# A change to a kernel

A Trainium2 kernel in raw Bass. Each change is traced through the code before it is run; then its result is given, and at the end why.

## The inputs

From the reference program:

~~~python
D_MODEL = 1024
BATCH = 1
SEQ = 512
DEPTH = 1
CHUNK = 128
N_SGU_GROUPS = 8
SGU_WIDTH = D_MODEL
SGU_GROUP_DIM = SGU_WIDTH // N_SGU_GROUPS
N_HEADS = 8
HEAD_DIM = 128
ATTN_WIDTH = N_HEADS * HEAD_DIM
Q_BLOCK = 128
D_FF = -(-8 * D_MODEL // (3 * 256)) * 256
EPS = 1e-6
_IN_SIZES = (SGU_WIDTH, SGU_WIDTH, ATTN_WIDTH, ATTN_WIDTH, ATTN_WIDTH, D_MODEL, D_MODEL, N_HEADS)
IN_WIDTH = sum(_IN_SIZES)
IN_SPLITS = tuple(int(s) for s in np.cumsum(_IN_SIZES)[:-1])
SC_WIDTH = D_MODEL // 4
SC_GROUPS = 4
SC_KERNEL = 3
SB_HEAD_DIM = 64
SB_HEADS = (D_MODEL // 4) // SB_HEAD_DIM
SB_WIDTH = SB_HEADS * SB_HEAD_DIM
SB_BLOCK = 128
SSM_INNER = D_MODEL // 2
SSM_HEAD_DIM = 64
SSM_HEADS = SSM_INNER // SSM_HEAD_DIM
SSM_GROUPS = 2
SSM_STATE = 64
SSM_CONV = 4
SSM_CHUNK = 256
SSM_CONV_DIM = SSM_INNER + 2 * SSM_GROUPS * SSM_STATE
N_BRANCH = 3
FFN_HIDDEN = -(-8 * D_MODEL // (3 * 256)) * 256
NORM_EPS = 1e-6
N_MOD = 6
IN_PROJ = sum(PROJ_SIZES)
def setup_inputs(seed=0):
    out = dict(first_inputs(seed))
    for name, value in second_inputs(seed + 1).items():
        if name != "x":
            out[name + "_2"] = value
    return out
def setup_inputs(seed=0):
    import zlib
    import numpy as np
    out = dict(_drawn_inputs(seed))
    spreads = {}
    factors = {'g_post_mix_2': 3.342,
     'g_pre_ffn_2': 2.841,
     'g_post_ffn_2': 3.59,
     'ssm_conv_b_2': 8.0,
     'ssm_a_log_2': 4.113,
     'ssm_d_2': 7.059,
     'ssm_norm_w_2': 8.0}
    for name, (base, spread) in spreads.items():
        noise = np.random.default_rng([zlib.crc32(name.encode()), seed]).standard_normal(out[name].shape)
        drawn = base * np.exp(spread * noise) if base else spread * noise
        out[name] = __import__('jax').numpy.asarray(drawn.astype(out[name].dtype))
    for name, factor in factors.items():
        out[name] = (out[name] * factor).astype(out[name].dtype)
    return out
~~~

## The kernel

This version passes the check below. Parts that the changes do not touch are left out, as marked.

~~~python
from contextlib import ExitStack
import numpy as np
import concourse.bass as bass
from concourse import mybir
F32 = mybir.dt.float32
F32R = mybir.dt.float32r
ALU = mybir.AluOpType
ACT = mybir.ActivationFunctionType
AX_X = mybir.AxisListType.X
P = 128
TOK = 512
NT = TOK // P
D = 1024
KD = D // P
FF = 2816
KF = FF // P
HEADS = 8
# ... lines 18 to 23 left out
SSM_HD = 64
CONV_K, SHORT_K = 4, 3
PAD = CONV_K
# ... lines 27 to 56 left out
UNITS, FIRST = lay_out_stream()
# ... lines 58 to 62 left out
STILL = Pace()
# ... lines 64 to 72 left out
def build(nc, a, out):
    with ExitStack() as ctx:
        base = 16512
        def at(name, kb, shape, dt=F32):
            return nc.alloc_sbuf_tensor_at(name, shape, dt, offset=base + int(kb * KB))
# ... lines 78 to 88 left out
        A = 96
# ... lines 90 to 109 left out
        act_hi = at("act_hi", A + 0, [P, KF, TOK], F32R)
        act_lo = at("act_lo", A + 44, [P, KF, TOK], F32R)
# ... lines 112 to 114 left out
        sc_lo = at("sc_lo", A + 12, [P, 2, TOK], F32R)
        ssm_hi = at("ssm_hi", A + 16, [P, 4, TOK], F32R)
# ... lines 117 to 123 stand in the diff
        sp_lo = at("sp_lo", A + 40, [P, 1280], F32R)
        conv_tmp = at("conv_tmp", A + 13, [P, TOK])
# ... lines 126 to 136 stand in the diff
        m2_lo = at("m2_lo", A + 56, [P, KD, TOK], F32R)
        sig = at("sig", A + 72, [P, 6, TOK])
        m2_tmp = at("m2_tmp", A + 84, [P, 2, TOK])
        M = 184
        ident_r = at("ident", M, [P, P], F32R)
        ident = ident_r[:].bitcast(F32)
        ones = at("ones", M + 0.5, [P, P])
        mask_qk = at("mask_qk", M + 1, [P, P], F32R)
        mask_st = at("mask_st", M + 1.5, [P, P], F32R)
# ... lines 146 to 151 left out
        mod_acc = at("mod_acc", M + 8.5, [P, 2, 512])
# ... lines 153 to 168 left out
        gain_4 = small("gain_4", KD)
        sgu_g = small("sgu_g", KD)
        bias_f = small("bias_f", 1)
        bias_dt = small("bias_dt", 1)
# ... lines 173 to 176 left out
        shift_col = [small(f"shift{n}", KD) for n in (1, 2)]
# ... lines 178 to 180 left out
        d_col = small("d_col", 4)
# ... lines 182 to 198 left out
        nacs_col = small("nacs_col", NT * HEADS)
        assert base + places[0] * KB <= 229344, places
        bank = ctx.enter_context(nc.psum_tensor("bank", [P, 8, 512], F32))
        def sems(*names):
            return [sem(n) for n in names]
# ... lines 204 to 208 left out
        dve_chain, act_chain, pool_chain = sems("dve_chain", "act_chain", "pool_chain")
        consts, small_in, small_2_in, gain_1_in = sems("consts", "small_in", "small_2_in", "gain_1_in")
        x_again, wf_split = sems("x_again", "wf_split")
        x_loaded = sems(*(f"x_loaded{t}" for t in range(NT)))
        y_squared, x_squared, y_root, x_root, ln_root = sems("y_squared", "x_squared", "y_root", "x_root", "ln_root")
        xn_a_ready, xn_b_ready, tr_ready = sems("xn_a_ready", "xn_b_ready", "tr_ready")
        h_hi_done, h_lo_done, stats_done, var_ready = sems("h_hi_done", "h_lo_done", "stats_done", "var_ready")
        gain_in, x_added, stored, sq_shifted = sems("gain_in", "x_added", "stored", "sq_shifted")
        c_ready, mod_zero, mod_b_in, mod_summed = sems("c_ready", "mod_zero", "mod_b_in", "mod_summed")
        mod_w_in = sems("mod_w_in0", "mod_w_in1")
        mod_read, mod_out = sems("mod_read", "mod_out")
        row_mm, row_lin, row_ln, row_ready, rows_turned, cols_ready = sems(
            "row_mm", "row_lin", "row_ln", "row_ready", "rows_turned", "cols_ready")
        rows_split = sem("rows_split")
        score_ready, max_ready, prob_ready, prob_scaled = sems("score_ready", "max_ready", "prob_ready", "prob_scaled")
        pt_ready, pt_copied, pv_done, head_out, gated_b = sems("pt_ready", "pt_copied", "pv_done", "head_out", "gated_b")
        wsp_tr, wsp_done, v_normed, sgu_ready = sems("wsp_tr", "wsp_done", "v_normed", "sgu_ready")
        merged, merged_hi, merged_lo = sems("merged", "merged_hi", "merged_lo")
        act_hi_done, act_lo_done = sems("act_hi_done", "act_lo_done")
        pads_zero, conv_even, conv_odd, silu_x, z_silu = sems("pads_zero", "conv_even", "conv_odd", "silu_x", "z_silu")
# ... lines 229 to 236 stand in the diff
        m2_ready, m2_hi_done, m2_lo_done = sems("m2_ready", "m2_hi_done", "m2_lo_done")
        def wait(eng, s, value):
            if not isinstance(value, int) or value > 0:
                eng.wait_ge(s, value)
        def wait_used(eng, n, pace=STILL):
            if n < 0:
                assert pace is STILL
                return
            kind, value = UNITS[n]["used"]
            if kind == "full":
                wait(eng, acc_full, value + pace.by(4 * pace.rounds))
            else:
                wait(eng, mid_used, value + pace.by(pace.mids))
        def wait_full(eng, n, b, pace=STILL):
            wait(eng, acc_full, UNITS[n]["full"] + b + 1 + pace.by(4 * pace.rounds))
        def wait_emptied(eng, n, b, pace=STILL):
            u = UNITS[n]
            wait(eng, emptied[2 * u["half"] + b], u["round"] + 1 + pace.by(pace.rounds))
        def ktiles(t, k, width):
            return t[:, :].rearrange("p (k c) -> p k c", c=width)[:, 0:k, :]
        class Chain:
            def __init__(self, eng, s):
                self.eng, self.sem, self.count, self.turn, self.each = eng, s, 0, None, 0
            def then(self, ins):
                self.count += 1
                ins.then_inc(self.sem, 1)
                self.wait()
            def wait(self):
                v = self.count if self.turn is None else self.count + self.turn * self.each
                self.eng.wait_ge(self.sem, v)
# ... lines 267 to 272 left out
        n_out, n_up, n_dn = FIRST["out"], FIRST["up"], FIRST["down"]
        n_qk2, n_v2, n_x, n_z, n_sc = (FIRST[s] for s in ("sbqk", "sbv", "xbc", "z", "sc"))
        n_mg, n_out2, n_up2, n_dn2 = FIRST["merge"], FIRST["out2"], FIRST["up2"], FIRST["down2"]
        WIDTH = [TOK - P * j for j in range(NT)]
        START = [sum(WIDTH[:j]) for j in range(NT)]
        ATT_TASKS = [(h, i) for h in range(HEADS) for i in range(NT)]
        SB_TASKS = [(h, j) for h in range(SB_HEADS) for j in reversed(range(NT))]
        SSD_TASKS = [(h, j) for h in range(HEADS) for j in range(NT)]
# ... lines 281 to 445 left out
        def _(gp):
# ... lines 447 to 485 left out
            def mod_pair(pair):
                for which, chunk in enumerate(MOD_PAIRS[pair]):
                    m, col = 2 * pair + which, 512 * chunk
                    acc = mod_acc[:, which, :]
                    wait(gp, mod_read, pair)
                    gp.memset(acc, 0.0).then_inc(mod_zero, 1)
                    gp.wait_ge(mod_zero, m + 1)
                    gp.dma_start(mod_acc[0:1, which, :], a["mod_b_2"][:, col:col + 512]).then_inc(mod_b_in, 16)
                    for k in range(KD):
                        s, step = k % 2, KD * m + k
                        for ahead in ([0, 1] if k == 0 else [k + 1] if k + 1 < KD else []):
                            gp.dma_start(mod_raw[:, ahead % 2, :], mod_w[ahead, :, col:col + 512]).then_inc(mod_w_in[ahead % 2], 16)
                        gp.wait_ge(mod_w_in[s], 16 * (step // 2 + 1))
                        then(gp.tensor_scalar(mod_raw[:, s, :], mod_raw[:, s, :], c_silu[:, k:k + 1], None, ALU.mult))
                        if k == 0:
                            gp.wait_ge(mod_b_in, 16 * (m + 1))
                        ins = gp.tensor_tensor(acc, acc, mod_raw[:, s, :], ALU.add)
                        if k + 1 < KD:
                            then(ins)
                        else:
                            ins.then_inc(mod_summed, 1)
                            gp.wait_ge(mod_summed, m + 1)
# ... lines 508 to 515 left out
            for t in range(NT):
                gp.wait_ge(var_ready, t + 1)
                var = mean_var[:, 2 * t + 1:2 * t + 2]
                then(gp.tensor_scalar(var, var, EPS, None, ALU.add))
                gp.tensor_tensor(inv_rms[:, t:t + 1], var, power[:], ALU.pow).then_inc(ln_root, 1)
# ... lines 521 to 526 stand in the diff
                wait_emptied(gp, n_x + c // 2, 1)
                for k in reversed(range(CONV_K)):
                    o = PAD - (CONV_K - 1) + k
                    x, w = xbc_raw[:, c, o:o + TOK], conv_w[:, 6 * k + c:6 * k + c + 1]
                    if k == CONV_K - 1:
                        then(gp.tensor_scalar(xs_t[:, c, :], x, w, conv_b[:, c:c + 1], ALU.mult, ALU.add))
                        continue
                    then(gp.tensor_scalar(conv_tmp[:], x, w, None, ALU.mult))
                    ins = gp.tensor_tensor(xs_t[:, c, :], xs_t[:, c, :], conv_tmp[:], ALU.add)
                    if k > 0:
                        then(ins)
# ... lines 538 to 547 stand in the diff
            post_norm(2)
            mod_pair(5)
        @block.scalar
        def _(act):
            then = Chain(act, act_chain).then
            def split(n, pace=STILL, part=None):
                if n >= len(UNITS):
                    return
                u = UNITS[n]
                s, size = u["slot"], 512 * u["kt"]
                wait(act, raw_in[s], u["raw"] + pace.by(pace.raw[s]))
                wait_used(act, n - 2, pace)
                cols = slice(0, size) if part is None else slice(size // 2 * part, size // 2 * (part + 1))
                ins = act.copy(w_hi[s][:, cols], raw[s][:, cols])
                if part != 0:
                    ins.then_inc(hi_done, 1)
# ... lines 564 to 570 left out
            def hi_part(c, gain, shift, k, g):
# ... lines 572 to 574 left out
                scale, src, dst = gain[:, k:k + 1], turned(k, g), h_hi[:, k, token_half(g)]
# ... lines 576 to 584 left out
            def post_norm(k, n0, units, xn, gain, shift):
# ... lines 586 to 597 left out
                for what, t in steps(ACT_LAST if k == 3 else ACT_STEPS):
                    if what == "q":
                        square_bank(1, t)
                    elif what == "e":
                        act.wait_ge(y_squared, 8 * k + NT + t + 1)
                        act.wait_ge(sq_shifted, 1)
                        act.activation(rms_y[:, t:t + 1], sq_y[:, NT + t:NT + t + 1], ACT.Sqrt,
                                       bias=sq_y[:, t:t + 1]).then_inc(y_root, 1)
# ... lines 606 to 626 left out
            def take(n, b, dst, pace=STILL, func=ACT.Copy, scale=1.0):
                wait_full(act, n, b, pace)
                act.activation(dst, bank[:, 2 * UNITS[n]["half"] + b, :], func, scale=scale).then_inc(
                    emptied[2 * UNITS[n]["half"] + b], 1)
# ... lines 631 to 683 left out
            with act.Fori(0, 2) as i:
                pace = pair_pace(i)
                for j in range(2):
                    split(n_k + j + 1, pace)
                    dst = k_t[:, bass.ds(4 * i + 2 * j, 1), :]
# ... lines 689 to 734 left out
            for s in range(len(SB_TASKS) + 1):
# ... lines 736 to 747 left out
                if s > 0:
                    w = WIDTH[SB_TASKS[s - 1][1]]
                    act.wait_ge(e_ready, s)
                    wait(act, av_done, s - 2)
                    act.activation(att[:, (s - 1) % 2, 0:w], bank[:, 4 + (s - 1) % 2, 0:w], ACT.Exp).then_inc(att_ready, 1)
# ... lines 753 to 758 left out
            for hp in range(2):
                act.wait_ge(av_done, 8 * (hp + 1))
                act.copy(sb_hi[:, hp, :], bank[:, 6 + hp, :]).then_inc(sb_hi_done, 1)
            act.preload_act_table(ACT.Silu)
            for c in range(6):
                act.wait_ge(conv_odd if c % 2 else conv_even, c // 2 + 1)
                act.activation(xs_t[:, c, :], xs_t[:, c, :], ACT.Silu).then_inc(silu_x, 1)
            for c in range(4):
                wait_emptied(act, n_z + c // 2, c % 2)
# ... lines 768 to 789 stand in the diff
                for f in range(2):
                    take(n, f, sig[:, 2 * g + f, :], pace, ACT.Sigmoid)
            def merged_hi_parts(pair, p, pace):
                for f in range(2):
                    act.wait_ge(m2_ready, 2 * pair + f + 1 + pace.by(2))
                    act.copy(m2_hi[:, bass.ds(2 * p + (2 * pair + f), 1), :].rearrange("p a n -> p (a n)"),
                             m2_tmp[:, f, :]).then_inc(m2_hi_done, 1)
            split(n_mg + 1)
            gate_pair(n_mg, 0, STILL)
            for c in range(2):
                act.wait_ge(short_done, c + 1)
                act.copy(sc_hi[:, c, :], sc_raw[:, 4 + c, PAD:PAD + TOK]).then_inc(sc_hi_done, 1)
# ... lines 802 to 804 left out
            for c in range(4):
                act.wait_ge(y_normed, c + 1)
                act.copy(ssm_hi[:, c, :], y_ssm[:, c, :]).then_inc(ssm_hi_done, 1)
# ... lines 808 to 821 left out
        def _(dve):
            chain = Chain(dve, dve_chain)
            then = chain.then
            def split(n, pace=STILL, part=None):
                if n >= len(UNITS):
                    return
                u = UNITS[n]
                s, size = u["slot"], 512 * u["kt"]
                wait(dve, hi_done, n + 1 + pace.by(pace.units))
                cols = slice(0, size) if part is None else slice(size // 2 * part, size // 2 * (part + 1))
                ins = dve.tensor_tensor(w_lo[s][:, cols], raw[s][:, cols], w_hi[s][:, cols].bitcast(F32), ALU.subtract)
                if part != 0:
                    ins.then_inc(lo_done, 1)
            def take(n, b, dst, pace=STILL):
                wait_full(dve, n, b, pace)
                dve.tensor_copy(dst, bank[:, 2 * UNITS[n]["half"] + b, :]).then_inc(emptied[2 * UNITS[n]["half"] + b], 1)
# ... lines 838 to 842 left out
            def lo_part(c, gain, shift, k, g):
                src, hi, lo = turned(k, g), h_hi[:, k, token_half(g)].bitcast(F32), h_lo[:, k, token_half(g)]
# ... lines 845 to 864 left out
            def post_norm(k, n0, units, old, xn, gain, shift):
# ... lines 866 to 870 left out
                wait(dve, gain_in, 16 * k)
                for j in range(units):
                    split(n0 + j + 1)
                    if k >= 2 and j == 0:
                        mod_gate(k + 2, k, 4 if k == 2 else 6)
# ... lines 876 to 881 stand in the diff
                    split(n0 + units + j + 1)
                for what, t in steps(DVE_LAST if k == 3 else DVE_STEPS):
                    if what == "m":
                        gain_bank(1, t)
                    elif what == "x":
# ... lines 887 to 895 left out
                        for half in range(2):
                            was = strips(old[:, t, HALVES[half]]) if k == 0 else x_part(t, half)
                            dve.scalar_tensor_tensor(x_part(t, half), y_part(k, t, half), inv_rms[:, t:t + 1], was,
                                                     ALU.mult, ALU.add).then_inc(x_added, 1)
# ... lines 900 to 925 left out
            def hidden(n0, which):
                def tile(n, m_hi, m_lo, j, pace):
                    wait_emptied(dve, n, 0, pace)
                    wait_full(dve, n, 1, pace)
                    wait(dve, lo_done, n + 2 + pace.by(pace.units))
                    up = 2 * UNITS[n]["half"] + 1
                    dve.tensor_tensor(bank[:, 4 + j, :], bank[:, up, :], silu_t[:, j, :], ALU.mult).then_inc(emptied[up], 1)
                    dve.wait_ge(act_hi_done, KF * which + (n - n0) + 1 + pace.by(2))
                    dve.tensor_tensor(m_lo, bank[:, 4 + j, :], m_hi.bitcast(F32), ALU.subtract).then_inc(act_lo_done, 1)
# ... lines 935 to 937 left out
                with dve.Fori(0, KF // 2 - 1) as i:
                    pace = pair_pace(i)
                    for j in range(2):
                        n, m = n0 + 2 + j, bass.ds(2 * i + (j + 2), 1)
                        split(n + 1, pace)
# ... lines 943 to 952 stand in the diff
                dve.wait_ge(mod_read, pair + 1)
                dve.tensor_tensor(gain_row[:, 0:512], gain_row[:, 0:512], bank[:, b, :], ALU.mult)
                dve.tensor_tensor(gain_row[:, 512:1024], gain_row[:, 512:1024], bank[:, b + 1, :], ALU.mult).then_inc(mod_out, 1)
            def split_rows(src, dst):
                then(dve.tensor_scalar(dst[:], h_hi[:, 0, :].bitcast(F32), 0.0, None, ALU.mult))
                then(dve.tensor_copy(dst[0:HEADS, :], src))
                dve.tensor_tensor(dst[32:32 + HEADS, :], src, dst[0:HEADS, :].bitcast(F32), ALU.subtract).then_inc(rows_split, 1)
            for what, t in steps(DVE_HEAD):
                if what == "n":
                    dve.wait_ge(x_root, t + 1)
                    for cols, ready in zip(HALVES, (xn_a_ready, xn_b_ready)):
                        dve.tensor_scalar(xn_1[:, t, cols], x_in[:, t, cols], inv_rms[:, t:t + 1], None, ALU.mult).then_inc(ready, 1)
# ... lines 965 to 986 left out
            ra, rb = row_a[0:HEADS, :], row_b[0:HEADS, :]
# ... lines 988 to 1027 left out
            for t in range(NT):
                dve.wait_ge(ln_root, t + 1)
                dve.tensor_scalar(v_sgu[:, t, :], v_sgu[:, t, :], mean_var[:, 2 * t:2 * t + 1], inv_rms[:, t:t + 1],
                                  ALU.subtract, ALU.mult).then_inc(v_normed, 1)
            dve.wait_ge(gated_b, KD)
            for f in range(KD):
# ... lines 1034 to 1037 left out
                wait(dve, merged_hi, f - 1)
                then(dve.scalar_tensor_tensor(
                    m.rearrange("p (c t) -> p c t", t=P), bank[:, 4 + f % 2, :].rearrange("p (c t) -> p c t", t=P),
                    sgu_g[:, f:f + 1], b_sp[:, f, :].unsqueeze(1).broadcast_to([P, NT, P]), ALU.mult, ALU.add))
                wait_emptied(dve, n, f % 2)
                then(dve.tensor_tensor(m, m, u_act[:, f % 2, :], ALU.mult))
                then(dve.scalar_tensor_tensor(m, gates[:, f, :], 1.0, m, ALU.add, ALU.mult))
                dve.tensor_tensor(m, m, q_t[:, f, :], ALU.add).then_inc(merged, 1)
                dve.wait_ge(merged_hi, f + 1)
                dve.scalar_tensor_tensor(mrg_lo[:, f, :], m, 0.5, mrg_hi[:, f, :].bitcast(F32), ALU.mult,
                                         ALU.subtract).then_inc(merged_lo, 1)
# ... lines 1049 to 1055 stand in the diff
                    split(n_qk2 + j + 1)
                if j == 0:
                    wait_full(dve, n_qk2, 1)
                    b = 2 * UNITS[n_qk2]["half"] + 1
# ... lines 1060 to 1074 stand in the diff
            dve.tensor_tensor_scan(rb, rb, rb, 0.0, ALU.add, ALU.bypass).then_inc(row_ready, 1)
            split(n_x + 1)
            dve.wait_ge(pads_zero, 1)
            def convolve(c, k):
                o = PAD - (CONV_K - 1) + k
                x, w, out_c = xbc_raw[:, c, o:o + TOK], conv_w[:, 6 * k + c:6 * k + c + 1], xs_t[:, c, :]
# ... lines 1081 to 1085 left out
                else:
                    dve.scalar_tensor_tensor(out_c, x, w, out_c, ALU.mult, ALU.add).then_inc(conv_even, 1)
            for s in range(len(SB_TASKS) + 2):
# ... lines 1089 to 1103 left out
                for q in SB_QUARTERS[s - 1] if 0 < s <= len(SB_TASKS) else []:
                    m = q // 4
                    if q % 4 == 3:
                        take(n_x + m, 1, xbc_raw[:, 2 * m + 1, PAD:PAD + TOK] if m < 3 else z_t[:, 2 * m - 5, :])
                        split(n_x + m + 2, part=0)
            for hp in range(2):
                dve.wait_ge(sb_hi_done, hp + 1)
                dve.tensor_tensor(sb_lo[:, hp, :], bank[:, 6 + hp, :], sb_hi[:, hp, :].bitcast(F32), ALU.subtract).then_inc(sb_lo_done, 1)
            dve.wait_ge(rows_turned, 1)
            dve.tensor_copy(dt_col[:], bank[:, 5, 0:NT * HEADS])
            dve.tensor_scalar(nacs_col[:], bank[:, 5, NT * HEADS:2 * NT * HEADS], -1.0, None, ALU.mult).then_inc(cols_ready, 1)
            dve.wait_ge(av_done, len(SB_TASKS))
# ... lines 1116 to 1155 stand in the diff
            wait_emptied(dve, n_sc + 1, 1)
            wait_emptied(dve, n_sc + 2, 0)
            wait_emptied(dve, n_sc + 2, 1)
            wait_emptied(dve, n_sc, 0)
            wait_emptied(dve, n_sc, 1)
            for c in range(2):
                p_, o_ = sc_raw[:, 2 + c, :], sc_raw[:, 4 + c, PAD:PAD + TOK]
# ... lines 1163 to 1166 left out
                dve.tensor_tensor(o_, o_, sc_raw[:, c, PAD:PAD + TOK], ALU.mult).then_inc(short_done, 1)
            for c in range(2):
                dve.wait_ge(sc_hi_done, c + 1)
                dve.tensor_tensor(sc_lo[:, c, :], sc_raw[:, 4 + c, PAD:PAD + TOK], sc_hi[:, c, :].bitcast(F32), ALU.subtract).then_inc(sc_lo_done, 1)
            dve.wait_ge(ss_ready, 1)
            dve.tensor_scalar(ms_ssm[:], bank[:, 4, 0:2 * NT], 1.0 / 256, EPS, ALU.mult, ALU.add).then_inc(ms2_ready, 1)
            split(n_mg + 2)
            dve.wait_ge(rr_ready, 1)
# ... lines 1175 to 1181 stand in the diff
                dve.scalar_tensor_tensor(y_ssm[:, c, :], y_ssm[:, c, :], norm_w[:, c:c + 1], bank[:, 4 + c // 2, :],
                                         ALU.mult, ALU.mult).then_inc(y_normed, 1)
            for c in range(4):
                dve.wait_ge(ssm_hi_done, c + 1)
                dve.tensor_tensor(ssm_lo[:, c, :], y_ssm[:, c, :], ssm_hi[:, c, :].bitcast(F32), ALU.subtract).then_inc(ssm_lo_done, 1)
            def merge(n, pair, p, pace):
# ... lines 1188 to 1218 left out
        def _(pe):
# ... lines 1220 to 1231 left out
            def feature_tile(n, f, pace=STILL, ks=range(KD)):
                u = UNITS[n]
                if ks[0] == 0:
                    wait(pe, lo_done, n + 1 + pace.by(pace.units))
                    wait(pe, emptied[2 * u["half"] + f], u["round"] + pace.by(pace.rounds))
                for k in ks:
                    feature_part(n, f, k)
# ... lines 1239 to 1268 left out
            def f_pairs(n0, turns):
                with pe.Fori(0, turns) as i:
                    for j in range(2):
                        for f in range(2):
                            feature_tile(n0 + j, f, pair_pace(i))
# ... lines 1274 to 1301 left out
            def down(n0, which):
                if which == 1:
                    with pe.Fori(0, 2) as c:
                        for j in range(6):
                            u = UNITS[n0 + j]
                            pe.wait_ge(act_lo_done, KF * which + u["k0"] + u["kt"])
                            token_unit(n0 + j, act_hi, act_lo, u["k0"], j == 0, j == 5, down_pace(c))
                    return
                for j in range(10):
# ... lines 1311 to 1316 stand in the diff
                    pe.wait_ge(h_lo_done, 2 * KD * c + KD)
                for t in (2 * g, 2 * g + 1):
# ... lines 1319 to 1325 left out
            def last_pair(n0, x_hi, x_lo, c, xn):
                first = UNITS[n0 - 1]["used"][0] == "full"
                for g in range(2):
                    for n in (n0, n0 + 1):
# ... lines 1330 to 1332 left out
                        wait(pe, lo_done, n + 1)
                        for t in (2 * g, 2 * g + 1):
                            ts = slice(P * t, P * t + P)
                            if n == n0 and first:
                                wait(pe, emptied[t], u["round"])
# ... lines 1338 to 1346 left out
            def narrow():
# ... lines 1348 to 1350 left out
                    ins = pe.matmul(bank[0:40, 4, :], both[:, k, :], h_lo[:, k, :], start=False, stop=k == KD - 1)
                ins.then_inc(row_mm, 1)
# ... lines 1353 to 1359 stand in the diff
                pe.wait_ge(mod_summed, 2 * pair + 2)
                for w in range(2):
                    ins = pe.matmul(bank[:, b + w, :], ones[:], mod_acc[:, w, :], start=True, stop=True)
                ins.then_inc(mod_read, 1)
            def head_row(h):
                return head_sel[:, h:h + 1].to_broadcast([P, P])
# ... lines 1366 to 1414 left out
            for f in range(KD):
                feature_tile(n_u + f // 2, f % 2)
                if f % 2 == 1:
                    pe.wait_ge(v_normed, NT)
                    pe.wait_ge(wsp_done, 2)
                    for g in (f - 1, f):
                        wait(pe, merged, g - 1)
                        for c in range(NT):
                            ins = pe.matmul(bank[:, 4 + g % 2, P * c:P * c + P], v_sgu[:, c, P * g:P * g + P], w_sp_t[:, g, :],
                                            start=True, stop=True)
# ... lines 1425 to 1438 stand in the diff
                wait_emptied(pe, n_qk2 + 1, f)
            for t in range(NT):
                wait_emptied(pe, n_v2, t)
            def eighth(r):
                feature_tile(n_x + r // 8, (r // 4) % 2, ks=range(2 * (r % 4), 2 * (r % 4) + 2))
            for s in range(len(SB_TASKS) + 2):
                if s < len(SB_TASKS):
                    h, j = SB_TASKS[s]
                    rows, w = slice(SSM_HD * (h % 2), SSM_HD * (h % 2) + SSM_HD), WIDTH[j]
                    wait(pe, att_ready, s - 1)
# ... lines 1449 to 1451 left out
                if 1 <= s <= len(SB_TASKS):
# ... lines 1453 to 1460 left out
                    for sp in (sp_hi, sp_lo):
                        ins = pe.matmul(o[:, 0:w], neg_suffix[:], sp[:, START[j]:START[j] + w], start=False, stop=sp is sp_lo,
                                        skip_group_check=True)
# ... lines 1464 to 1466 left out
                if s >= 2:
                    h, j = SB_TASKS[s - 2]
                    pe.wait_ge(att_ready, s - 1)
                    rows = slice(SSM_HD * (h % 2), SSM_HD * (h % 2) + SSM_HD)
# ... lines 1471 to 1488 left out
            for j in range(NT):
                for c in range(4):
                    ins = pe.transpose(bank[:, 4 + j, P * c:P * c + P], xs_t[:, c, P * j:P * j + P], ident[:])
                ins.then_inc(xs_turned, 1)
            for s in range(8):
                g, j = divmod(s, NT)
                rows = slice(SSM_HD * g, SSM_HD * g + SSM_HD)
                if s < 4:
                    pe.wait_ge(xdt_done, s + 1)
                else:
                    pe.wait_ge(cb_done, s - 3)
                pe.matmul(bank[:, 4 + s % 4, 0:WIDTH[j]], xs_t[rows, 4, P * j:P * j + P], xs_t[rows, 5, P * j:TOK],
# ... lines 1501 to 1526 stand in the diff
            def branches(n, pace):
                u = UNITS[n]
                hi, lo = ktiles(w_hi[u["slot"]], 8, 256), ktiles(w_lo[u["slot"]], 8, 256)
                wait(pe, lo_done, n + 1 + pace.by(pace.units))
                for f in range(2):
                    fs = slice(P * f, P * f + P)
                    wait(pe, emptied[2 + f], u["round"] + pace.by(pace.rounds))
# ... lines 1534 to 1540 left out
            for g in range(2):
                for t in range(NT):
                    for c in (2 * g, 2 * g + 1):
                        q = NT * g + t
                        ins = pe.matmul(bank[:, 4, q:q + 1], z_t[:, c, P * t:P * t + P], ones[:, 0:1],
                                        start=(c % 2 == 0), stop=(c % 2 == 1))
            ins.then_inc(ss_ready, 1)
            gate_unit(n_mg + 1, STILL)
            pe.wait_ge(rr_diags, 1)
            for g in range(2):
# ... lines 1551 to 1557 stand in the diff
            pe.wait_ge(ssm_lo_done, 4)
            pe.wait_ge(mod_out, 4)
            branches(n_mg + 3, STILL)
            with pe.Fori(0, 3) as p:
                for g in range(3):
                    gate_unit(n_mg + 4 + g, merge_pace(p))
                branches(n_mg + 7, merge_pace(p))
# ... lines 1565 to 1589 left out
~~~

## The check

Each version is built for the chip and then run in the instruction-level simulator with its race detector on. The run must end, and the outputs must be finite and agree with the reference within bounds. A version can fail by a data race, a semaphore race, a deadlock, NaN or inf, wrong values, a read of memory that it has not written, or a refusal by the build. The simulator fills memory that was never written with NaN and refuses most reads of bytes that still belong to an earlier tile.

## Change 1, to the kernel above

~~~diff
--- before.py
+++ after.py
@@ -117,7 +117,7 @@
         ssm_lo = at("ssm_lo", A + 24, [P, 4, TOK], F32R)
         qk2 = at("qk2", A + 16, [P, 4, TOK])
         v2 = at("v2", A + 24, [P, NT, 256])
-        sc_raw = at("sc_raw", A + 16, [P, 6, TOK + PAD])
+        sc_raw = at("sc_raw", A + 18, [P, 6, TOK + PAD])
         z_t = at("z_t", A + 32, [P, 4, TOK])
         y_ssm = at("y_ssm", A + 40, [P, 4, TOK])
         sp_hi = at("sp_hi", A + 8, [P, 1280], F32R)
@@ -126,11 +126,13 @@
         xs_t = at("xs_t", A + 48, [P, 6, TOK])
         sp_tmp = at("sp_tmp", A + 60, [P, 2, TOK])
         att = at("att", A + 64, [P, 2, TOK])
-        xdt = at("xdt", A + 60, [P, NT, TOK])
+        xdt = at("xdt", A + 60, [P, NT * HEADS, 2 * SSM_HD], F32R)
+        xdt_tmp = at("xdt_tmp", A + 76, [P, NT, TOK])
         xbc_raw = at("xbc_raw", A + 68, [P, 6, TOK + PAD])
-        cb = at("cb", A + 68, [P, 2, 1280])
-        decay = at("decay", A + 78, [P, 2, TOK])
-        g_ssd = at("g_ssd", A + 82, [P, 2, TOK])
+        cb = at("cb", A + 8, [P, 2, 1280])
+        decay = [at(f"decay{j}", A + kb, [P, TOK - P * j]) for j, kb in enumerate((56, 58, 30.5, 59.5))]
+        g_hi = at("g_hi", A + 76, [P, 1280], F32R)
+        g_lo = at("g_lo", A + 81, [P, 1280], F32R)
         a_rows = at("a_rows", A + 86, [P, TOK], F32R)
         rr_diag = at("rr_diag", A + 68, [P, 2 * NT, P])
         m2_hi = at("m2_hi", A + 40, [P, KD, TOK], F32R)
@@ -229,8 +231,10 @@
         z2_ready, ln_done, sp_ready, e_ready, att_ready, av_done, sb_hi_done, sb_lo_done = sems(
             "z2_ready", "ln_done", "sp_ready", "e_ready", "att_ready", "av_done", "sb_hi_done", "sb_lo_done")
         short_done, sc_hi_done, sc_lo_done = sems("short_done", "sc_hi_done", "sc_lo_done")
-        xs_turned, xdt_done, cb_ready, cb_done = sems("xs_turned", "xdt_done", "cb_ready", "cb_done")
-        dec_ready, dec_done, g_ready, ys_done, y_pair = sems("dec_ready", "dec_done", "g_ready", "ys_done", "y_pair")
+        xs_turned, xdt_done, xdt_hi_done, xdt_lo_done, cb_ready, cb_done = sems(
+            "xs_turned", "xdt_done", "xdt_hi_done", "xdt_lo_done", "cb_ready", "cb_done")
+        dec_ready, dec_done, g_ready, g_hi_done, g_lo_done, ys_done, y_head, y_pair = sems(
+            "dec_ready", "dec_done", "g_ready", "g_hi_done", "g_lo_done", "ys_done", "y_head", "y_pair")
         y_gated, sq_done, ss_ready, ms2_ready, rr_ready = sems("y_gated", "sq_done", "ss_ready", "ms2_ready", "rr_ready")
         rr_diags, rr_spread = sems("rr_diags", "rr_spread")
         y_normed, ssm_hi_done, ssm_lo_done = sems("y_normed", "ssm_hi_done", "ssm_lo_done")
@@ -521,6 +525,7 @@
             post_norm(0)
             mod_pair(1)
             mod_pair(2)
+            mod_pair(3)
             post_norm(1)
             gp.wait_ge(pads_zero, 1)
             for c in (1, 3, 5):
@@ -538,10 +543,17 @@
                     else:
                         ins.then_inc(conv_odd, 1)
                         gp.wait_ge(conv_odd, c // 2 + 1)
-            mod_pair(3)
-            for c in range(4):
+            def square_y(c):
                 gp.wait_ge(y_gated, c + 1)
                 gp.tensor_tensor(z_t[:, c, :], y_ssm[:, c, :], y_ssm[:, c, :], ALU.mult).then_inc(sq_done, 1)
+            for s, (h, j) in enumerate(SSD_TASKS):
+                cols = slice(START[j], START[j] + WIDTH[j])
+                gp.wait_ge(g_hi_done, s + 1)
+                wait(gp, ys_done, s - 3)
+                gp.tensor_tensor(g_lo[:, cols], decay[j][:], g_hi[:, cols].bitcast(F32), ALU.subtract).then_inc(g_lo_done, 1)
+                if s % 8 == 6 and s > 8:
+                    square_y(s // 8 - 1)
+            square_y(3)
             gp.wait_ge(ms2_ready, 1)
             gp.tensor_tensor(rr_ssm[:], ms_ssm[:], power[:, 0:1].to_broadcast([P, 2 * NT]), ALU.pow).then_inc(rr_ready, 1)
             mod_pair(4)
@@ -768,22 +780,32 @@
                 act.activation(z_t[:, c, :], z_t[:, c, :], ACT.Silu).then_inc(z_silu, 1)
             take(n_sc, 0, sc_raw[:, 0, PAD:PAD + TOK])
             act.preload_act_table(ACT.Exp)
+            for j in range(NT):
+                act.wait_ge(xdt_done, j + 1)
+                act.copy(xdt[:, HEADS * j:HEADS * j + HEADS, 0:SSM_HD],
+                         xdt_tmp[:, j, :].rearrange("p (h d) -> p h d", d=SSM_HD)).then_inc(xdt_hi_done, 1)
             for s in range(8):
                 g, j = divmod(s, NT)
                 act.wait_ge(cb_ready, s + 1)
                 act.copy(cb[:, g, START[j]:START[j] + WIDTH[j]], bank[:, 4 + s % 4, 0:WIDTH[j]]).then_inc(cb_done, 1)
-            for s, (h, j) in enumerate(SSD_TASKS):
-                w = WIDTH[j]
-                act.wait_ge(dec_ready, s + 1)
-                wait(act, g_ready, s - 1)
-                act.activation(decay[:, s % 2, 0:w], bank[:, 4 + s % 2, 0:w], ACT.Exp,
-                               bias=nacs_col[:, HEADS * j + h:HEADS * j + h + 1]).then_inc(dec_done, 1)
+            for s in range(len(SSD_TASKS) + 1):
+                if s < len(SSD_TASKS):
+                    h, j = SSD_TASKS[s]
+                    act.wait_ge(dec_ready, s + 1)
+                    wait(act, g_lo_done, s - 3)
+                    act.activation(decay[j][:], bank[:, 4 + s % 2, 0:WIDTH[j]], ACT.Exp,
+                                   bias=nacs_col[:, HEADS * j + h:HEADS * j + h + 1]).then_inc(dec_done, 1)
+                if s > 0:
+                    j = SSD_TASKS[s - 1][1]
+                    act.wait_ge(g_ready, s)
+                    wait(act, ys_done, s - 4)
+                    act.copy(g_hi[:, START[j]:START[j] + WIDTH[j]], decay[j][:]).then_inc(g_hi_done, 1)
                 if s in (0, 1):
                     split(n_sc + 2, part=s)
-                if s == 16:
+                if s == 17:
                     take(n_sc + 1, 0, sc_raw[:, 2, PAD:PAD + TOK])
-                if s in (17, 18):
-                    split(n_mg, part=s - 17)
+                if s in (18, 19):
+                    split(n_mg, part=s - 18)
             take(n_sc + 2, 0, sc_raw[:, 4, PAD:PAD + TOK])
             act.preload_act_table(ACT.Sigmoid)
             def gate_pair(n, g, pace):
@@ -876,6 +898,8 @@
                         dve.wait_ge(mod_out, 3 + k)
                 for t in range(NT):
                     gain_bank(0, t)
+                if k == 1:
+                    mod_columns(3, gain_4, True)
                 if k == 3:
                     dve.tensor_scalar(sq_y[:, 0:NT], sq_y[:, 0:NT], EPS, None, ALU.add).then_inc(sq_shifted, 1)
                 for j in range(units - 1):
@@ -943,10 +967,11 @@
                         tile(n, act_hi[:, m, :].rearrange("p a n -> p (a n)"), act_lo[:, m, :].rearrange("p a n -> p (a n)"), j, pace)
             def mod_columns(pair, dst, scale):
                 dve.wait_ge(mod_read, pair + 1)
+                src = bank[:, 7, KD * pair:KD * pair + KD]
                 if scale:
-                    ins = dve.scalar_tensor_tensor(dst[:], bank[:, 7, 0:KD], 1.0, dst[:], ALU.add, ALU.mult)
+                    ins = dve.scalar_tensor_tensor(dst[:], src, 1.0, dst[:], ALU.add, ALU.mult)
                 else:
-                    ins = dve.tensor_copy(dst[:], bank[:, 7, 0:KD])
+                    ins = dve.tensor_copy(dst[:], src)
                 ins.then_inc(mod_out, 1)
             def mod_gate(pair, k, b):
                 dve.wait_ge(gain_in, 16 * k)
@@ -1049,7 +1074,9 @@
             post_norm(0, n_out, 2, x_in, xn_2, gain_2, None)
             hidden(n_up, 0)
             dve.wait_ge(small_2_in, 16 * SMALL_2)
+            dve.wait_ge(mod_read, 3)
             mod_columns(1, gain_3, True)
+            mod_columns(2, shift_col[1], False)
             post_norm(1, n_dn, 6, None, xn_1, gain_3, shift_col[0])
             for j in range(2):
                 if j > 0:
@@ -1060,15 +1087,14 @@
                     dve.tensor_scalar(qk2[:, 1, :], bank[:, b, :], SSM_HD ** -0.5, None, ALU.mult).then_inc(emptied[b], 1)
                 else:
                     take(n_qk2 + j, 1, qk2[:, 3, :])
+            dve.memset(xbc_raw[:, :, 0:PAD], 0.0).then_inc(pads_zero, 1)
             split(n_v2 + 1)
+            dve.wait_ge(row_mm, 2)
+            then(dve.tensor_scalar(ra, bank[0:HEADS, 4, :], bias_dt[0:HEADS, :], None, ALU.add))
+            dve.tensor_tensor(ra, ra, bank[32:32 + HEADS, 4, :], ALU.add).then_inc(row_lin, 1)
             for t in range(1, NT, 2):
                 wait_full(dve, n_v2, t)
                 dve.tensor_copy(v2[:, t, :], bank[:, t, 0:256]).then_inc(emptied[t], 1)
-            mod_columns(2, shift_col[1], False)
-            dve.memset(xbc_raw[:, :, 0:PAD], 0.0).then_inc(pads_zero, 1)
-            dve.wait_ge(row_mm, 2)
-            then(dve.tensor_scalar(ra, bank[0:HEADS, 4, :], bias_dt[0:HEADS, :], None, ALU.add))
-            dve.tensor_tensor(ra, ra, bank[32:32 + HEADS, 4, :], ALU.add).then_inc(row_lin, 1)
             dve.wait_ge(row_ln, 2)
             then(dve.scalar_tensor_tensor(ra, ra, 0.0, rb, ALU.max, ALU.add))
             then(dve.tensor_scalar(rb, ra, a_neg[0:HEADS, :], -1.0, ALU.mult, ALU.mult))
@@ -1116,40 +1142,46 @@
             dve.memset(sc_raw[:, 2:4, 0:PAD], 0.0).then_inc(pads_zero, 1)
             for j in range(NT):
                 dve.wait_ge(xs_turned, j + 1)
-                dve.tensor_tensor(xdt[:, j, :].rearrange("p (h d) -> p h d", d=SSM_HD),
+                dve.tensor_tensor(xdt_tmp[:, j, :].rearrange("p (h d) -> p h d", d=SSM_HD),
                                   bank[:, 4 + j, :].rearrange("p (h d) -> p h d", d=SSM_HD),
                                   dt_col[:, HEADS * j:HEADS * j + HEADS].unsqueeze(2).broadcast_to([P, HEADS, SSM_HD]),
                                   ALU.mult).then_inc(xdt_done, 1)
-            take(n_sc, 1, sc_raw[:, 1, PAD:PAD + TOK])
             dve.wait_ge(row_ready, 1)
             split_rows(rb, a_rows)
-            def gate_z(c):
+            for j in range(NT):
+                cols = slice(HEADS * j, HEADS * j + HEADS)
+                dve.wait_ge(xdt_hi_done, j + 1)
+                dve.tensor_tensor(xdt[:, cols, SSM_HD:], xdt_tmp[:, j, :].rearrange("p (h d) -> p h d", d=SSM_HD),
+                                  xdt[:, cols, 0:SSM_HD].bitcast(F32), ALU.subtract).then_inc(xdt_lo_done, 1)
+            take(n_sc, 1, sc_raw[:, 1, PAD:PAD + TOK])
+            def finish_head(h):
+                c, rows = h // 2, slice(SSM_HD * (h % 2), SSM_HD * (h % 2) + SSM_HD)
+                o = bank[:, 6 + h % 2, :]
+                dve.wait_ge(ys_done, NT * (h + 1))
+                dve.tensor_copy(y_ssm[rows, c, :], o[SSM_HD:P, :])
+                then(dve.tensor_tensor(y_ssm[rows, c, :], y_ssm[rows, c, :], o[0:SSM_HD, :], ALU.add))
+                dve.nop().then_inc(y_head, 1)
+            def finish_pair(c):
+                then(dve.scalar_tensor_tensor(y_ssm[:, c, :], xs_t[:, c, :], d_col[:, c:c + 1], y_ssm[:, c, :], ALU.mult, ALU.add))
                 dve.wait_ge(z_silu, c + 1)
-                dve.wait_ge(y_pair, c + 1)
                 dve.tensor_tensor(y_ssm[:, c, :], y_ssm[:, c, :], z_t[:, c, :], ALU.mult).then_inc(y_gated, 1)
             for s, (h, j) in enumerate(SSD_TASKS):
-                w, g = WIDTH[j], h // 4
                 dve.wait_ge(dec_done, s + 1)
                 if s == 0:
                     dve.wait_ge(cb_done, 8)
-                wait(dve, ys_done, s - 1)
-                dve.tensor_tensor(g_ssd[:, s % 2, 0:w], decay[:, s % 2, 0:w], cb[:, g, START[j]:START[j] + w],
-                                  ALU.mult).then_inc(g_ready, 1)
+                dve.tensor_tensor(decay[j][:], decay[j][:], cb[:, h // 4, START[j]:START[j] + WIDTH[j]], ALU.mult).then_inc(g_ready, 1)
                 if s in (0, 1):
                     split(n_sc + 2, part=s)
-                if s == 16:
+                if j == 3 and h > 0:
+                    finish_head(h - 1)
+                if s == 17:
                     take(n_sc + 1, 1, sc_raw[:, 3, PAD:PAD + TOK])
-                if s in (17, 18):
-                    split(n_mg, part=s - 17)
-                if s % 8 == 2 and s > 8:
-                    finish_pair = (s - 8) // 8
-                    dve.wait_ge(ys_done, 8 * (finish_pair + 1))
-                    dve.scalar_tensor_tensor(y_ssm[:, finish_pair, :], xs_t[:, finish_pair, :], d_col[:, finish_pair:finish_pair + 1],
-                                             bank[:, 6 + finish_pair % 2, :], ALU.mult, ALU.add).then_inc(y_pair, 1)
-                    gate_z(finish_pair)
-            dve.wait_ge(ys_done, len(SSD_TASKS))
-            dve.scalar_tensor_tensor(y_ssm[:, 3, :], xs_t[:, 3, :], d_col[:, 3:4], bank[:, 7, :], ALU.mult, ALU.add).then_inc(y_pair, 1)
-            gate_z(3)
+                if s in (18, 19):
+                    split(n_mg, part=s - 18)
+                if j == 1 and h > 0 and h % 2 == 0:
+                    finish_pair(h // 2 - 1)
+            finish_head(HEADS - 1)
+            finish_pair(3)
             take(n_sc + 2, 1, sc_raw[:, 5, PAD:PAD + TOK])
             split(n_mg + 1)
             wait_emptied(dve, n_sc + 1, 0)
@@ -1175,7 +1207,6 @@
             for q in range(2 * NT):
                 ins = dve.tensor_scalar(rr_diag[:, q, :], ident[:], rr_ssm[:, q:q + 1], None, ALU.mult)
             ins.then_inc(rr_diags, 1)
-            mod_columns(3, gain_4, True)
             split(n_mg + 3)
             for c in range(4):
                 dve.wait_ge(rr_spread, c // 2 + 1)
@@ -1311,6 +1342,9 @@
                     u = UNITS[n0 + j]
                     pe.wait_ge(act_lo_done, KF * which + u["k0"] + u["kt"])
                     token_unit(n0 + j, act_hi, act_lo, u["k0"], j % 6 == 0, j == 5, STILL)
+                    if j == 5:
+                        pe.wait_ge(mod_out, 3)
+                        mod_columns(3)
                 last_pair(n0 + 10, act_hi, act_lo, 2, xn_1)
             def turn_half(c, xn, g):
                 if g == 1:
@@ -1353,7 +1387,7 @@
             def mod_columns(pair):
                 pe.wait_ge(mod_summed, 2 * pair + 2)
                 for q in range(KD):
-                    ins = pe.matmul(bank[:, 7, q:q + 1], mod_acc[:, q // 4, P * (q % 4):P * (q % 4) + P], ones[:, 0:1],
+                    ins = pe.matmul(bank[:, 7, KD * pair + q:KD * pair + q + 1], mod_acc[:, q // 4, P * (q % 4):P * (q % 4) + P], ones[:, 0:1],
                                     start=True, stop=True)
                 ins.then_inc(mod_read, 1)
             def mod_gate(pair, b):
@@ -1425,14 +1459,15 @@
                         ins.then_inc(sgu_ready, 1)
             out_chunks(n_out, mrg_hi, mrg_lo, merged_lo, 1, xn_2)
             first_pair(1, xn_2, n_up)
-            f_pairs(n_up + 2, KF // 2 - 1)
+            f_pairs(n_up + 2, 5)
             mod_columns(1)
+            f_pairs(n_up + 12, KF // 2 - 6)
+            mod_columns(2)
             down(n_dn, 0)
             first_pair(2, xn_1, n_qk2)
             pe.wait_ge(wf_split, 4)
             narrow()
             token_unit(n_v2, h_hi, h_lo, 0, True, True, STILL, 256)
-            mod_columns(2)
             pe.wait_ge(row_lin, 2)
             for f in range(2):
                 wait_emptied(pe, n_qk2, f)
@@ -1501,26 +1536,23 @@
                           start=True, stop=True).then_inc(cb_ready, 1)
             pe.wait_ge(cb_done, 8)
             pe.wait_ge(rows_split, 2)
-            for s in range(len(SSD_TASKS) + 2):
+            pe.wait_ge(xdt_lo_done, NT)
+            for s in range(len(SSD_TASKS) + 3):
                 if s < len(SSD_TASKS):
-                    (h, j), b = SSD_TASKS[s], 4 + s % 2
-                    w = WIDTH[j]
+                    (h, j), o = SSD_TASKS[s], bank[:, 4 + s % 2, :]
                     wait(pe, dec_done, s - 1)
-                    if w > P:
-                        pe.matmul(bank[:, b, P:w], head_row(h), a_rows[:, P * j + P:TOK], start=True, stop=True)
-                    pe.matmul(bank[:, b, 0:P], head_row(h), a_rows[:, P * j:P * j + P], start=True, stop=False)
-                    pe.matmul(bank[:, b, 0:P], ident_r[:], mask_st[:], start=False, stop=True).then_inc(dec_ready, 1)
-                    if s % 2 == 0:
-                        r = s // 2
-                        feature_tile(n_sc + 1 + r // 8, (r // 4) % 2, ks=range(2 * (r % 4), 2 * (r % 4) + 2))
-                if s >= 2:
-                    h, j = SSD_TASKS[s - 2]
-                    rows = slice(SSM_HD * (h % 2), SSM_HD * (h % 2) + SSM_HD)
-                    pe.wait_ge(g_ready, s - 1)
-                    if h % 2 == 0 and j == 0:
-                        wait(pe, y_pair, h // 2 - 1)
-                    pe.matmul(bank[rows, 6 + (h // 2) % 2, P * j:TOK], xdt[:, j, SSM_HD * h:SSM_HD * h + SSM_HD], g_ssd[:, s % 2, 0:WIDTH[j]],
-                              start=(j == 0), stop=(j == NT - 1)).then_inc(ys_done, 1)
+                    pe.matmul(o[:, 0:WIDTH[j]], head_row(h), a_rows[:, P * j:TOK], start=True, stop=True)
+                    pe.matmul(o[:, 0:P], ident_r[:], mask_st[:], start=False, stop=True, skip_group_check=True).then_inc(dec_ready, 1)
+                    feature_tile(n_sc + 1 + s // 16, (s // 8) % 2, ks=range(s % 8, s % 8 + 1))
+                if s >= 3:
+                    h, j = SSD_TASKS[s - 3]
+                    pe.wait_ge(g_lo_done, s - 2)
+                    if j == 0:
+                        wait(pe, y_head, h - 1)
+                    for g in (g_hi, g_lo):
+                        ins = pe.matmul(bank[:, 6 + h % 2, P * j:TOK], xdt[:, HEADS * j + h, :], g[:, START[j]:START[j] + WIDTH[j]],
+                                        start=(j == 0 and g is g_hi), stop=(j == NT - 1 and g is g_lo))
+                    ins.then_inc(ys_done, 1)
             def gate_unit(n, pace):
                 for f in range(2):
                     feature_tile(n, f, pace)
@@ -1551,7 +1583,6 @@
                 for t in range(NT):
                     ins = pe.matmul(bank[:, 4 + g, P * t:P * t + P], ones[:], rr_diag[:, NT * g + t, :], start=True, stop=True)
                 ins.then_inc(rr_spread, 1)
-            mod_columns(3)
             gate_unit(n_mg + 2, STILL)
             pe.wait_ge(sb_lo_done, 2)
             pe.wait_ge(sc_lo_done, 2)
~~~

### Trace

1. The hunks, in diff order.
 - Layout: `sc_raw` moves to A+18. `xdt` becomes 16 KiB at A+60. `xdt_tmp` is at A+76 and `cb` at A+8. There are four `decay` tensors, plus `g_hi` and `g_lo` at A+76 and A+81.
 - Semaphores: `xdt_hi_done`, `xdt_lo_done`, `g_hi_done`, `g_lo_done`, `y_head`.
 - gp: `mod_pair(3)` moves earlier; there is a `g_lo` subtraction per task and `square_y` inside the loop.
 - act: xdt hi copies, new decay waits, `g_hi` copies, shifted takes and splits.
 - dve: `mod_columns` 1, 2 and 3 move and use bank 7 columns `KD * pair`. The row work is reordered. `finish_head` and `finish_pair` replace the direct pair finish.
 - pe: `mod_columns` calls move and `f_pairs` is cut in two. The SSD loop runs three steps behind, with 128-row outputs in banks 6 and 7.

2. Bytes, as offsets from A in KiB. `cb` is 2*1280*4 = 10 KiB, 8..18. `sc_raw` is 6*516*4 = 12384 bytes, 18..30.09. `decay[2]` is 30.5..31.5 and `z_t` starts at 32. `decay[0]` is 56..58, `decay[1]` 58..59.5 and `decay[3]` 59.5..60, so these three lie on `xs_t` rows 4 and 5. `xdt` is 60..76, `g_hi` 76..81, `g_lo` 81..86 and `a_rows` 86..88. Nothing live together overlaps except through `xs_t` and `xdt_tmp`, tested next.

3. Does `decay` destroy `xs_t` rows 4 and 5 too early? Their PE readers are the eight cb matmuls. PE then runs `pe.wait_ge(cb_done, 8)` before any `dec_ready`, and act writes decay only after `act.wait_ge(dec_ready, s + 1)`. Closed. `xdt_tmp` (76..84) lies under `g_hi`; its last reader is the dve xdt lo subtraction, before `g_ready` 1, and `g_hi` waits for `g_ready`. Closed.

4. `xdt_tmp` also covers `xbc_raw` rows 4 and 5 (76.06..80.09). The gp conv reads row 5. Dve writes after `xs_turned`, and the wait in front of the transposes is in lines left out, so this stays undecided. The act `xdt` copies stand after act's own six silu waits on conv.

5. The mod columns. Pairs 1, 2 and 3 use columns 8, 16 and 24 of bank 7, eight wide. Dve waits for `mod_read` 3 before reading pairs 1 and 2, so PE is not writing pair 2 meanwhile. PE waits for `mod_out` 3 before pair 3. Dve `mod_columns(3)` follows `gain_bank(0, t)`, and PE issues it after unit j=5 of that chunk. gp `mod_pair(3)` waits for `mod_read` 3, which PE raises before `down`. No cycle. The two `f_pairs` calls make 5 + 5 turns, as 10 before.

6. SSD slots. Act exp for task s waits for `g_lo_done` s-3, the last reader of the same `decay[j]` being task s-4. `g_hi` for task s-1 waits for `ys_done` s-4, and its last PE reader is task s-5. `g_lo` for task s waits for `ys_done` s-3, its last reader being task s-4. PE rewrites bank 4+s%2 after `dec_done` s-1. All counts are exact.

7. Deadlock? PE step s issues dec s, then waits for `g_lo_done` s-2, task s-3. At s=3 that is task 0, needing dec 0 and, because act copies `g_hi` for task 0 only after its exp of task 1, dec 1. Dve `finish_head(0)` at s=7 waits for `ys_done` 4, which PE gives at step 6. PE step 11 (h=2, j=0) waits for `y_head` 1, given at dve s=7. A middle trip, h=4: PE step 19 needs `y_head` 3, from dve s=15. At the end, `finish_head(7)` waits for 32, reached at PE step 34. No cycle.

8. PSUM. For h and j=0 the `g_hi` matmul has start=True over the whole bank 6+h%2; later ones accumulate on narrower columns whose bits are set. The decay mask matmul, start=False, adds onto bits set by the full-width matmul. Rows 0..63 take xdt hi and rows 64..127 take xdt lo, and `finish_head` adds the halves. The add has one SBUF input and one PSUM input, so only one PSUM input; legal.

9. Inside `finish_head`, is the read ordered after the write? The lines are `dve.tensor_copy(y_ssm[rows, c, :], o[SSM_HD:P, :])`, then `then(dve.tensor_tensor(y_ssm[rows, c, :], y_ssm[rows, c, :], o[0:SSM_HD, :], ALU.add))`. The copy has no `then`, increments nothing, and no wait stands between the two. At h=0 the copy writes `y_ssm[0:64, 0, :]` and the next Vector instruction reads the same 512 columns. The `then` waits only after the add. The Trainium skill's VectorE page states that the drain between Vector instructions does not make a same-engine read-after-write safe, with stale tails measured. The suspicion does not close: nothing orders the pair. The removed block had `dve.wait_ge(y_pair, c + 1)` between the same engine's write and read of `y_ssm`; that wait has gone. It is first met at s=7, on every schedule.

10. Are both heads of a pair ready at `finish_pair`? `if j == 3 and h > 0: finish_head(h - 1)` gives head 0 at s=7, head 1 at s=11, head 2 at s=15. `if j == 1 and h > 0 and h % 2 == 0: finish_pair(h // 2 - 1)` gives pair 0 at h=2, j=1, s=9. Pair 0 is heads 0 and 1, so `finish_pair(0)` reads `y_ssm[64:128, 0, :]` two tasks before `finish_head(1)` writes it. At s=11 `finish_head(1)` overwrites those rows with ungated sums lacking the d term. Pairs 1 (s=17 against 19) and 2 (s=25 against 27) do likewise; only pair 3 is right. The bytes at A+40 held `act_hi`, `act_lo` and `sp_lo` data, so the early read meets old contents, bytes that still belong to an earlier tile, and the simulator refuses it; if it did not, the final odd-head values would be wrong.

11. gp `square_y(0)` at s=14 waits for `g_hi_done` 15, which follows `g_ready` 15 and so `finish_head(1)`. It reads ordered but wrong rows. `square_y` writes `z_t` row 0 after `y_gated`, past the gate's read. Closed for ordering.

12. Ranking. The unwaited copy-then-add on `y_ssm` comes first, at s=7, and is independent of timing. The pair order at s=9 would fail the check even with the first fault absent. The run is forecast to stop with a data race on `y_ssm` between two Vector instructions.

Verdict before the run: it fails with a data race (chance of passing: 3 in 100).

### Result

The version failed with a data race.

~~~text
RaceCondition: Single-core race (core 0)
READ(y_ssm_94) without proper synchronization with prior op WRITE(y_ssm_94) which is DVE instruction #578, but this READ is only synchronized with DVE instructions through #575.
Prior Instruction I-4717 : DVE TensorCopy wait:S[ys_done]>=4 out=[dt.float32@y_ssm_94_set:[[2048, 64], [1, 512]]] in=[dt.float32@bank_set+265216:[[4096, 64], [1, 512]]] 
Current Instruction I-4718 : DVE TensorTensor out=[dt.float32@y_ssm_94_set:[[2048, 64], [1, 512]]] in=[dt.float32@y_ssm_94_set:[[2048, 64], [1, 512]], dt.float32@bank_set+3072:[[4096, 64], [1, 512]]] op=AluOpType.add  update:S[dve_chain]++1
~~~

## Trying a fix

Step 9 found it: WRITE #578 (I-4717) is the `finish_head` copy, the READ is the add I-4718, covered only through #575. The copy needs its own chained wait. Step 10's slip is mended too: `finish_pair` must follow both heads, so odd `h`, `j == 1`.

~~~diff
--- before.py
+++ after.py
@@ -1159,5 +1159,5 @@
                 o = bank[:, 6 + h % 2, :]
                 dve.wait_ge(ys_done, NT * (h + 1))
-                dve.tensor_copy(y_ssm[rows, c, :], o[SSM_HD:P, :])
+                then(dve.tensor_copy(y_ssm[rows, c, :], o[SSM_HD:P, :]))
                 then(dve.tensor_tensor(y_ssm[rows, c, :], y_ssm[rows, c, :], o[0:SSM_HD, :], ALU.add))
                 dve.nop().then_inc(y_head, 1)
@@ -1179,5 +1179,5 @@
                 if s in (18, 19):
                     split(n_mg, part=s - 18)
-                if j == 1 and h > 0 and h % 2 == 0:
+                if j == 1 and h > 1 and h % 2 == 1:
                     finish_pair(h // 2 - 1)
             finish_head(HEADS - 1)
~~~

The chained wait completes the copy before the add. Pairs 0, 1 and 2 finish at s=13, 21 and 29, after heads 1, 3 and 5 at s=11, 19 and 27. The gp squares at s=14, 22 and 30 wait for `y_gated` raised one task earlier, so no cycle appears. The remaining risk is a later fault in the merge, where left-out lines touch the moved tensors, or in the values. Chance of passing: 85 in 100.

The patched version passed the check.

The run confirms that both hunks together pass the check; neither was run alone, and the patched version was not run on a chip. The first hunk cures the reported fault: the copy now has its own increment and wait. It gives up only what overlap there was between copy and add. The second moves pairs 0, 1 and 2 four tasks later and keeps the split sums. No other place to mend shows in the printed lines.

## Why change 1 failed

The deciding rule is in the message and in the Trainium skill's VectorE page: queue order and the drain do not make a same-engine read-after-write safe. Before the change, one instruction formed the sum with the d term, and `dve.wait_ge(y_pair, c + 1)` stood between it and the gate.

The stale tail measured there on trn2 was seen by a copy of only the tail just written, not by a full-width read like this one. By that page's model of held instructions, the add would start only when the copy has finished, because the copy reads PSUM from partition 64 and the add from partition 0. Harm on a chip is therefore not shown; the detector asks for the semaphore wait in any case.

The pair order was a separate fault, which the first run never reached. Its rule is program order: a wait cannot supply a value that the same engine writes only later in its queue.

The trace in hindsight. Step 9 decided it. Step 1 has one slip: in the Vector code `mod_columns(1, gain_3, True)` does not move. It is an unchanged line that gains `dve.wait_ge(mod_read, 3)` before it, and only the calls for pairs 2 and 3 move. Nothing in the forecast rests on that. Step 10's second fault recounts correctly (s=9 against 11, 17 against 19, 25 against 27). The patched version does not have it; its effect in the failing version was not run. Step 4 rested on a left-out wait before the transposes. The patched version keeps that layout, so the simulator raises no objection to it, nor to the slot counts of step 6 or the cycle check of step 7; this settles nothing for a chip.

To carry over. When one Vector instruction is split into two that build a result in place, check that a wait that covers the completion of the first stands before the second reads. Then recount at which loop trip each consumer of the pieces runs.
